# A change to a kernel

A Trainium2 kernel in Tile for eight cores. Each change is traced through the code before it is run; then its result is given, and at the end why.

## The inputs

From the reference program:

~~~python
D_MODEL = 1024
BATCH = 1
SEQ = 1024
DEPTH = 1
HEAD_DIM = 64
BLK = 128
A_GROUPS = ((128, 1), (512, 4), (2048, 16))
A_HEADS = 4
B_Q_HEADS = 8
B_KV_HEADS = 2
B_WINDOW = 128
C_HEADS = 4
N_BRANCH = 3
NUM_BUCKETS = 32
MAX_DISTANCE = max(w for w, _ in A_GROUPS)
D_FF = 4 * D_MODEL
CONV_WIDTH = 3
EPS = 1e-6
A_WIDTH = A_HEADS * HEAD_DIM
B_WIDTH = B_Q_HEADS * HEAD_DIM
C_WIDTH = C_HEADS * HEAD_DIM
B_GROUP = B_Q_HEADS // B_KV_HEADS
N_A_GROUP_HEADS = len(A_GROUPS) * A_HEADS
N_BIAS_HEADS = N_A_GROUP_HEADS + B_Q_HEADS
A_QKV_COLS = 3 * N_A_GROUP_HEADS * HEAD_DIM
B_Q_COLS = B_WIDTH
B_KV_COLS = 2 * B_KV_HEADS * HEAD_DIM
C_QKV_COLS = 3 * C_WIDTH
GATE_COLS = N_BRANCH * D_MODEL
OFF_B_Q = A_QKV_COLS
OFF_B_KV = OFF_B_Q + B_Q_COLS
OFF_C = OFF_B_KV + B_KV_COLS
OFF_GATE = OFF_C + C_QKV_COLS
IN_COLS = OFF_GATE + GATE_COLS
SCALE = HEAD_DIM ** -0.5
kernel_name = 'hybrid_dilated_swa_stickbreak_convffn'
_drawn_inputs = setup_float32
def setup_float32(seed: int = 0) -> dict:
    key = jax.random.key(0)
    ks = jax.random.split(key, 17)
    def nrm(k, shape, scale):
        return jax.random.normal(k, shape, jnp.float32) * scale
    def gain(k):
        return 1.0 + nrm(k, (DEPTH, D_MODEL), 0.1)
    return {
        'x': nrm(ks[0], (BATCH, SEQ, D_MODEL), 1.0),
        'rel_bias': nrm(ks[1], (NUM_BUCKETS, N_BIAS_HEADS), 0.5),
        'attn_pre_norm': gain(ks[2]),
        'w_in': nrm(ks[3], (DEPTH, D_MODEL, IN_COLS), D_MODEL ** -0.5),
        'b_gate': nrm(ks[4], (DEPTH, N_BRANCH, D_MODEL), 0.1),
        'sinks': nrm(ks[5], (DEPTH, B_Q_HEADS), 0.5),
        'w_br_a': nrm(ks[6], (DEPTH, A_WIDTH, D_MODEL), A_WIDTH ** -0.5),
        'w_br_b': nrm(ks[7], (DEPTH, B_WIDTH, D_MODEL), B_WIDTH ** -0.5),
        'w_br_c': nrm(ks[8], (DEPTH, C_WIDTH, D_MODEL), C_WIDTH ** -0.5),
        'w_out': nrm(ks[9], (DEPTH, D_MODEL, D_MODEL), D_MODEL ** -0.5),
        'attn_post_norm': gain(ks[10]),
        'ffn_pre_norm': gain(ks[11]),
        'w_up': nrm(ks[12], (DEPTH, D_MODEL, 2 * D_FF), D_MODEL ** -0.5),
        'conv_w': nrm(ks[13], (DEPTH, CONV_WIDTH, 2 * D_FF), CONV_WIDTH ** -0.5),
        'conv_b': nrm(ks[14], (DEPTH, 2 * D_FF), 0.02),
        'w_down': nrm(ks[15], (DEPTH, D_FF, D_MODEL), D_FF ** -0.5),
        'ffn_post_norm': gain(ks[16]),
    }
def setup_float32(seed=0):
    import zlib
    import numpy as np
    out = dict(_drawn_inputs(seed))
    spreads = {}
    factors = {'sinks': 8.0, 'conv_b': 3.48}
    for name, (base, spread) in spreads.items():
        noise = np.random.default_rng([zlib.crc32(name.encode()), seed]).standard_normal(out[name].shape)
        drawn = base * np.exp(spread * noise) if base else spread * noise
        out[name] = __import__('jax').numpy.asarray(drawn.astype(out[name].dtype))
    for name, factor in factors.items():
        out[name] = (out[name] * factor).astype(out[name].dtype)
    return out
def setup_inputs():
    return {k: jnp.asarray(v).astype(jnp.bfloat16) for k, v in setup_float32(0).items()}
~~~

## The kernel

This version passes the check below.

~~~python
import numpy as np
import ml_dtypes
from concourse import mybir
import concourse.bass as bass
from concourse.libnrt import PhysicalAddress, logical_to_physical_core_id
from concourse.kernels.custom_comms.operand import get_peer_info
BF = mybir.dt.bfloat16
F32 = mybir.dt.float32
AF = mybir.ActivationFunctionType
OP = mybir.AluOpType
AX = mybir.AxisListType
GROUPS = [list(range(8))]
NEG = -1e30
EPS = 1e-6
def input_shard_spec():
    return {}
def _bucket(dist):
    nf = np.maximum(dist, 1).astype(np.float32)
    ratio = np.log(nf / np.float32(16)) / np.float32(np.log(2048 / 16)) * np.float32(16)
    large = np.minimum(16 + ratio.astype(np.int32), 31)
    return np.where(dist < 16, dist, large)
def _segment(dists, ok, mult=1):
    n = len(dists)
    m = np.zeros((33, n), np.float32)
    b = _bucket(np.maximum(dists * mult, 0))
    for i in range(n):
        m[b[i] if ok[i] else 32, i] = 1.0
    return m
def _onehots():
    y = np.arange(320)
    ev, od = 2 * (191 - y), 2 * (192 - y) - 1
    win = lambda d, hi: (d >= 0) & (d <= hi)
    segs = [_segment(ev, win(ev, 128)), _segment(od, win(od, 128))]
    z = np.arange(383)
    d1 = 255 - z
    segs.append(_segment(d1, win(d1, 128), 4))
    z = np.arange(255)
    d2 = 127 - z
    segs.append(_segment(d2 // 2, (d2 >= 0) & (d2 % 2 == 0), 16))
    z = np.arange(192)
    e, o = 2 * (127 - z), 2 * (128 - z) - 1
    segs += [_segment(e, win(e, 127)), _segment(o, win(o, 127))]
    offs = np.cumsum([0] + [s.shape[1] for s in segs])
    return np.concatenate(segs, 1), [int(v) for v in offs]
def kernel(tc, ins, outs):
    nc = tc.nc
    P = 128
    bf = ml_dtypes.bfloat16
    onehot, seg = _onehots()
    nx = onehot.shape[1]
    tau = np.concatenate([2 * np.arange(64), 2 * np.arange(64) + 1])
    ident = np.eye(P)
    anti = np.eye(P)[::-1]
    tri = -(tau[:, None] >= tau[None, :]).astype(np.float32)
    cm = np.zeros((2, P, 64), np.float32)
    for par in range(2):
        cm[par] = tau[:, None] < (2 * np.arange(64) + par)[None, :]
    fold = np.tile(np.eye(64), (2, 2))
    consts = np.concatenate([ident, anti, tri, -np.ones((P, P)), fold, np.tile(np.eye(32), (4, 4))], 1).astype(bf)
    c_dram = nc.inline_tensor(consts, name="kc_mats")
    oh_dram = nc.inline_tensor(onehot.astype(bf), name="kc_onehot")
    cm_dram = nc.inline_tensor(cm.astype(bf), name="kc_cmask")
    bias_dram = nc.dram_tensor("bias_vecs", [4, nx], BF)
    spid = nc.sync.partition_id()
    sh, sp_ = spid // 2, spid % 2
    gpid = nc.gpsimd.partition_id()
    allpid = nc.partition_id()
    gh, gp = gpid // 2, gpid % 2
    x = ins["x"][0]
    w_in = ins["w_in"][0].rearrange("(k p) c -> p k c", p=P)
    keep = tc.alloc_tile_pool(name="keep", bufs=1)
    cmat = keep.tile([P, 6 * P], BF, name="cmat")
    xall = keep.tile([P, 8, 1024], BF, name="xall", tag="big")
    wout = keep.tile([P, 8, 1024], BF, name="wout")
    wup = keep.tile([P, 8, 2, 512], BF, name="wup")
    wdown = keep.tile([P, 4, 1024], BF, name="wdown")
    gpost = keep.tile([P, 1024], BF, name="gpost")
    gffn = keep.tile([P, 1024], BF, name="gffn")
    gfin = keep.tile([P, 512], BF, name="gfin")
    gfin4 = keep.tile([P, 256], BF, name="gfin4")
    xown = keep.tile([P, 1024], BF, name="xown")
    small = keep.tile([P, 35], F32, name="small")
    convwf = small[:, 0:24].rearrange("p (j g f) -> p j g f", j=3, g=2)
    convbf = small[:, 24:32].rearrange("p (g f) -> p g f", g=2)
    got_o = keep.tile([P, 8, 128], BF, name="got_o")
    got_g = keep.tile([P, 8, 3, 128], BF, name="got_g")
    mhalf = keep.tile([P, 1], F32, name="mhalf")
    IDENT, ANTI, TRI, NONES = (cmat[:, i * P:(i + 1) * P] for i in range(4))
    fold = keep.tile([P, 2 * P], F32, name="fold")
    front = tc.alloc_tile_pool(name="front", bufs=1)
    watt = front.tile([P, 8, 15, 64], BF, name="watt")
    wgate = front.tile([P, 8, 3, 128], BF, name="wgate")
    hT = front.tile([P, 8, 1024], BF, name="hT")
    hTo = front.tile([P, 8, 512], BF, name="hTo")
    gpre = front.tile([P, 1024], BF, name="gpre")
    oh_sb = front.tile([33, nx], BF, name="oh_sb")
    tbl = front.tile([33, 4], BF, name="tbl")
    cmask = front.tile([P, 64], BF, name="cmask")
    nsink = front.tile([P, 1], F32, name="nsink")
    crow = front.tile([35, P], BF, name="crow")
    relb = front.tile([32, 20], BF, name="relb")
    sink8 = front.tile([P, 8], BF, name="sink8")
    cm2 = front.tile([P, 2, 64], BF, name="cm2")
    bgh = front.tile([P, 3], F32, name="bgh")
    kTf = {n: front.tile([P, 1024], BF, name="kTf" + n) for n in ("C", "0", "B")}
    qT = {n: front.tile([P, 512], BF, name="qT" + n) for n in ("C", "0", "1", "2")}
    kT = {n: front.tile([P, 512], BF, name="kT" + n) for n in ("1", "2")}
    qTB = front.tile([P, 1024], BF, name="qTB")
    for t in (kTf["C"], qT["C"], kTf["0"], qTB, kTf["B"]):
        nc.vector.memset(t[64:128, :], 0.0)
    for t in (qT["0"], qT["1"], qT["2"], kT["1"], kT["2"]):
        nc.gpsimd.memset(t[64:128, :], 0.0)
    xv = x.rearrange("(n i two) d -> n two i d", n=8, two=2)
    def load_x(i):
        nc.sync.dma_start(out=xall[:, i, :], in_=xv[i])
    def load_cols(dsts, base, step, mult):
        for g, dst in enumerate(dsts):
            nc.sync.dma_start(out=watt[:, :, dst, :],
                              in_=w_in[:, :, bass.ds(base + g * step + mult * 64, 64)])
    warm = front.tile([P, 1], F32, name="warm")
    nc.vector.memset(warm[:], 0.0)
    nc.scalar.activation(warm[:], warm[:], AF.Square)
    nc.scalar.dma_start(out=gpre[:], in_=ins["attn_pre_norm"][0:1, :].to_broadcast([P, 1024]))
    nc.scalar.dma_start(out=cmat[:], in_=c_dram[:, :])
    OC = 2304 + 512 + 256
    for i in range(4):
        load_x(i)
    load_cols((6,), 768, 256, sh)
    load_cols((7,), OC + 256, 256, sh)
    for i in range(4, 8):
        load_x(i)
    load_cols((3, ), OC, 256, sh)
    load_cols((2,), 512, 256, sh)
    load_cols((8,), 2304, 64, spid)
    nc.sync.dma_start(out=relb[:], in_=ins["rel_bias"][:, :])
    nc.sync.dma_start(out=oh_sb[:], in_=oh_dram[:, :])
    nc.sync.dma_start(out=cm2[:], in_=cm_dram[:, :, :].rearrange("o p c -> p o c"))
    nc.sync.dma_start(out=sink8[:], in_=ins["sinks"][0:1, :].to_broadcast([P, 8]))
    load_cols((9,), 2304 + 512, 64, spid // 4)
    load_cols((10,), 1536, 256, sh)
    load_cols((11,), 2304 + 512 + 128, 64, spid // 4)
    load_cols((12,), OC + 512, 256, sh)
    load_cols((0, 1), 0, 256, sh)
    load_cols((4, 5), 1024, 256, sh)
    load_cols((13, 14), 1792, 256, sh)
    nc.sync.dma_start(out=crow[32:35, :], in_=ins["b_gate"][0, :, bass.ds(spid * 128, 128)])
    for gv in range(2):
        for j in range(3):
            nc.sync.dma_start(out=crow[8 * j + 4 * gv:8 * j + 4 * gv + 4, :], in_=ins["conv_w"][0, j, bass.ds(gv * 4096 + spid * 512, 512)].rearrange("(f p) -> f p", p=P))
        nc.sync.dma_start(out=crow[24 + 4 * gv:28 + 4 * gv, :], in_=ins["conv_b"][0, bass.ds(gv * 4096 + spid * 512, 512)].rearrange("(f p) -> f p", p=P))
    def late_loads():
        for br in range(3):
            nc.sync.dma_start(out=wgate[:, :, br, :],
                              in_=w_in[:, :, bass.ds(3840 + (0, 2, 1)[br] * 1024 + spid * 128, 128)])
    nc.vector.memset(tbl[32:33, :], NEG)
    nc.vector.memset(mhalf[:], -0.5)
    pspool = tc.alloc_tile_pool(name="ps", bufs=1, space=bass.MemoryType.PSUM)
    def ps_tr():
        return pspool.tile([P, 1024], BF, name="ps_tr", tag="tr", bufs=2)
    def ps_mm():
        return pspool.tile([P, 512], F32, name="ps_mm", tag="mm", bufs=2)
    def ps_g():
        return pspool.tile([P, 512], F32, name="ps_g", tag="g", bufs=1)
    def ps_s():
        return pspool.tile([P, 512], F32, name="ps_s", tag="s", bufs=2)
    def ps_o():
        return pspool.tile([P, 512], F32, name="ps_o", tag="o", bufs=1)
    def rstd_of(ssq, out):
        nc.vector.tensor_scalar(ssq, ssq, EPS, None, OP.add)
        nc.gpsimd.tensor_tensor(out, ssq, mhalf[:], OP.pow)
    xns = {}
    vall = front.tile([P, 8, 3, P], BF, name="vall")
    v1 = front.tile([P, 4, P], BF, name="v1")
    v2 = front.tile([P, 4, P], BF, name="v2")
    def ones(i):
        for t in {4: (vall[:, 0:2],), 5: (vall[:, 2:4],), 6: (vall[:, 4:6],), 7: (vall[:, 6:8], v1[:], v2[:])}.get(i, ()):
            cols = t[..., 64:128]
            first = cols[0:1, 0, 0, 0:1] if len(cols.shape) == 4 else cols[0:1, 0, 0:1]
            nc.gpsimd.tensor_copy(first, hTo[0:1, 0, i * 64:i * 64 + 1])
            nc.gpsimd.memset(cols, 1.0)
    def norm(i):
        ssq = front.tile([P, 1], F32, name="ssq", tag="ssq", bufs=4)
        rs = front.tile([P, 1], F32, name="rs", tag="rs", bufs=4)
        jk = front.tile([P, 1024], BF, name="junk", tag="junk", bufs=1)
        nc.scalar.activation(jk[:], xall[:, i, :], AF.Square, scale=1.0 / 32, accum_out=ssq[:])
        rstd_of(ssq[:], rs[:])
        xn = front.tile([P, 1024], BF, name="xn", tag="xn", bufs=4)
        nc.vector.tensor_tensor(xn[:], xall[:, i, :], gpre[:], OP.mult)
        nc.vector.tensor_scalar(xn[:], xn[:], rs[:], None, OP.mult)
        xns[i] = xn
    def tposed(i):
        xn = xns.pop(i)
        with tc.high_priority():
            pt = ps_tr()
            for k in range(8):
                nc.tensor.transpose(pt[:, k * P:(k + 1) * P], xn[:, k * P:(k + 1) * P], IDENT)
            src = pt[:].rearrange("p (k t) -> p k t", k=8)
            (nc.scalar.copy if i % 2 else nc.vector.tensor_copy)(hT[:, :, i * P:(i + 1) * P], src)
        nc.gpsimd.tensor_copy(hTo[:, :, i * 64:(i + 1) * 64], hT[:, :, bass.ds(gp * 64 + i * 128, 64)])
        ones(i)
    def norm_tiles(a, b):
        for i in range(a, b):
            norm(i)
            if i > a:
                tposed(i - 1)
        tposed(b - 1)
    def wpair(k, a):
        return watt[:, k, a:a + 2, :].rearrange("p a c -> p (a c)")
    def proj_pair(a, own, half, outa, outb, sa=1.0, sb=1.0):
        pm = ps_mm()
        for k in range(8):
            rhs = hTo[:, k, :] if own else hT[:, k, half * 512:(half + 1) * 512]
            nc.tensor.matmul(pm[:], lhsT=wpair(k, a), rhs=rhs, start=(k == 0), stop=(k == 7))
        nc.scalar.activation(outa[0:64], pm[0:64, :], AF.Copy, scale=sa)
        if sb == 1.0:
            nc.vector.tensor_copy(outb[0:64], pm[64:128, :])
        else:
            nc.vector.tensor_scalar(outb[0:64], pm[64:128, :], sb, None, OP.mult)
    hs = lambda t, h: t[:, h * 512:(h + 1) * 512]
    def vtile(i):
        pm = ps_g() if i % 2 else ps_mm()
        for k in range(8):
            nc.tensor.matmul(pm[:, 0:192], lhsT=hT[:, k, i * P:(i + 1) * P], rhs=watt[:, k, 10:13, :], start=(k == 0), stop=(k == 7))
        nc.vector.tensor_copy(vall[:, i, :, 0:64], pm[:, 0:192].rearrange("p (a c) -> p a c", a=3))
    send_o = front.tile([P, 8, 128], BF, name="send_o")
    send_g = front.tile([P, 8, 3, 128], BF, name="send_g")
    def to_slots(dst, src, h):
        if h == 0:
            d = dst.rearrange("p (t s) (two j) -> p two t s j", s=2, two=2)
            r = src.rearrange("p (t two s i) -> p two t s i", two=2, s=2, i=32)
            return [(d[:, par, :, :, 0:32], r[:, par]) for par in range(2)]
        d = dst.rearrange("p (t s) (two j) -> p two t s j", s=4, two=2)
        r = src.rearrange("p (g t two s i) -> p g two t s i", g=2, two=2, s=4, i=16)
        return [(d[:, par, :, :, 32 + 16 * g:48 + 16 * g], r[:, g, par]) for g in range(2) for par in range(2)]
    def own_slots(dst, src):
        return [(dst[:, :, 0:32], src[:, 0:256].rearrange("p (s i) -> p s i", s=8)),
                (dst[:, :, 32:64].rearrange("p s (g i) -> p g s i", g=2),
                 src[:, 256:512].rearrange("p (g s i) -> p g s i", g=2, s=8))]
    def gates():
        for br in range(3):
            for h in range(2):
                pm = ps_g()
                for k in range(8):
                    nc.tensor.matmul(pm[:], lhsT=wgate[:, k, br, :], rhs=hT[:, k, h * 512:(h + 1) * 512], start=(k == 0), stop=(k == 7))
                    yield
                th = front.tile([P, 512], F32, name="th", tag="th", bufs=2)
                nc.scalar.activation(th[:], pm[:], AF.Tanh, bias=bgh[:, br:br + 1], scale=0.5)
                for d, r in to_slots(send_g[:, :, br, :], th[:], h):
                    nc.gpsimd.tensor_scalar(d, r, 0.5, 0.5, OP.mult, OP.add)
    gate_steps = gates()
    def pull(n):
        for _ in range(n):
            next(gate_steps, None)
    norm_tiles(0, 4)
    proj_pair(6, False, 0, hs(kTf["0"], 0), hs(kTf["C"], 0))
    proj_pair(8, False, 0, hs(qTB, 0), hs(kTf["B"], 0), 0.125, 1.0)
    for m in range(3):
        nc.gpsimd.tensor_copy(tbl[0:32, m:m + 1], relb[:, bass.ds(gh + 4 * m, 1)])
    nc.gpsimd.tensor_copy(tbl[0:32, 3:4], relb[:, bass.ds(gpid + 12, 1)])
    bv = front.tile([4, nx], BF, name="bv")
    for c0 in range(0, nx, 512):
        n = min(512, nx - c0)
        pb = ps_s()
        nc.tensor.matmul(pb[0:4, 0:n], lhsT=tbl[0:33, :], rhs=oh_sb[0:33, c0:c0 + n], start=True, stop=True)
        nc.scalar.copy(bv[:, c0:c0 + n], pb[0:4, 0:n])
    nc.sync.dma_start(out=bias_dram[:, :], in_=bv[:])
    h0 = front.tile([P, 3, 2, 64], BF, name="h0")
    h1 = front.tile([P, 256], BF, name="h1")
    h2 = front.tile([P, 128], BF, name="h2")
    hB = front.tile([P, 2, 2, 64], BF, name="hB")
    def hankel(row, off, np_, dims):
        base = bias_dram[row:row + 1, :]
        return bass.AP(tensor=base.tensor, offset=row * nx + off, ap=[[1, np_]] + dims)
    def hankel_dyn(row, off_expr, np_, dims, lim):
        v = bias_dram[row:row + 1, bass.ds(off_expr, lim)]
        return bass.AP(tensor=v.tensor, offset=v.offset, ap=[[1, np_]] + dims)
    nc.sync.dma_start(out=h0[:, :, 0, :], in_=hankel_dyn(0, sp_ * 320, P, [[64, 3], [1, 64]], 319))
    nc.sync.dma_start(out=h0[:, :, 1, :], in_=hankel_dyn(0, 321 - sp_ * 321, P, [[64, 3], [1, 64]], 319))
    nc.sync.dma_start(out=h1[:], in_=hankel(1, seg[2], P, [[1, 256]]))
    nc.sync.dma_start(out=h2[:], in_=hankel(2, seg[3], P, [[1, 128]]))
    sE, sO = seg[4], seg[5]
    nc.sync.dma_start(out=hB[0:64, :, 0, :], in_=hankel(3, sO, 64, [[64, 2], [1, 64]]))
    nc.sync.dma_start(out=hB[0:64, :, 1, :], in_=hankel(3, sE, 64, [[64, 2], [1, 64]]))
    nc.sync.dma_start(out=hB[64:128, :, 0, :], in_=hankel(3, sE, 64, [[64, 2], [1, 64]]))
    nc.sync.dma_start(out=hB[64:128, :, 1, :], in_=hankel(3, sO + 1, 64, [[64, 2], [1, 64]]))
    late_loads()
    norm_tiles(4, 8)
    nc.gpsimd.tensor_copy(cmask[:], cm2[:, bass.ds(gp, 1), :].rearrange("p o c -> p (o c)"))
    nc.gpsimd.tensor_scalar(nsink[:], sink8[:, bass.ds(gpid, 1)], -1.0, None, OP.mult)
    proj_pair(6, False, 1, hs(kTf["0"], 1), hs(kTf["C"], 1))
    pc = ps_tr()
    nc.tensor.transpose(pc[:, 0:35], crow[:], IDENT[0:35, 0:35])
    nc.vector.tensor_copy(small[:], pc[:, 0:35])
    for br in range(3):
        o = 32 + (0, 2, 1)[br]
        nc.vector.tensor_scalar(bgh[:, br:br + 1], small[:, o:o + 1], 0.5, None, OP.mult)
    proj_pair(2, True, 0, qT["2"][:], qT["C"][:], 0.125, 0.125)
    zoff = [0]
    for j in range(8):
        zoff.append(zoff[-1] + 512 - 64 * j)
    hi = front.tile([P, zoff[8]], BF, name="hi")
    lo = front.tile([P, zoff[8]], BF, name="lo")
    for j in range(8):
        n = 512 - 64 * j
        z = ps_s()
        nc.tensor.matmul(z[:, 0:n], lhsT=kTf["C"][:, j * P:(j + 1) * P], rhs=qT["C"][:, 64 * j:512], start=True, stop=True)
        s = slice(zoff[j], zoff[j] + n)
        spf = front.tile([P, 512], F32, name="spf", tag="spf", bufs=2)
        nc.scalar.activation(spf[:, 0:n], z[:, 0:n], AF.Softplus)
        nc.vector.tensor_tensor(spf[:, 0:64], spf[:, 0:64], cmask[:], OP.mult)
        nc.vector.tensor_copy(hi[:, s], spf[:, 0:n])
        nc.gpsimd.tensor_tensor(lo[:, s], spf[:, 0:n], hi[:, s], OP.subtract)
    proj_pair(0, True, 0, qT["0"][:], qT["1"][:], 0.125, 0.125)
    proj_pair(4, True, 0, kT["1"][:], kT["2"][:])
    proj_pair(8, False, 1, hs(qTB, 1), hs(kTf["B"], 1), 0.125, 1.0)
    for i in range(8):
        vtile(i)
    pm = ps_mm()
    hTov = lambda k: hTo[:, k, :]
    for r in range(2):
        for b in range(2):
            u = r * 2 + b
            for k in range(8):
                nc.tensor.matmul(pm[:, u * 64:(u + 1) * 64], lhsT=hTo[:, k, 256 * b + r:256 * b + r + 255:2], rhs=watt[:, k, 13, :], start=(k == 0), stop=(k == 7))
    for u in range(4):
        for k in range(8):
            lhs = hTo[:, k, u:u + 509:4]
            nc.tensor.matmul(pm[:, 256 + u * 64:256 + (u + 1) * 64], lhsT=lhs, rhs=watt[:, k, 14, :], start=(k == 0), stop=(k == 7))
    nc.vector.tensor_copy(v1[:, :, 0:64], pm[:, 0:256].rearrange("p (a c) -> p a c", a=4))
    nc.vector.tensor_copy(v2[:, :, 0:64], pm[:, 256:512].rearrange("p (a c) -> p a c", a=4))
    wbr = keep.tile([P, 8, 1024], BF, name="wbr", tag="big")
    for t in (wbr[0:1, 0, 0:1], wout[0:1, 0, 0:1], wup[0:1, 0, 0, 0:1], wdown[0:1, 0, 0:1], gpost[0:1, 0:1], gffn[0:1, 0:1], gfin[0:1, 0:1], gfin4[0:1, 0:1], xown[0:1, 0:1]):
        nc.gpsimd.tensor_copy(t, wgate[0:1, 0, 2, 0:1])
    wb = {n: ins["w_br_" + n][0] for n in "abc"}
    nc.sync.dma_start(out=wbr[0:64, 0:4, :], in_=wb["a"].rearrange("(h q) d -> q h d", q=64))
    nc.sync.dma_start(out=wbr[0:64, 4:8, :], in_=wb["c"].rearrange("(h q) d -> q h d", q=64))
    nc.sync.dma_start(out=wbr[64:128, :, :], in_=wb["b"].rearrange("(h q) d -> q h d", q=64))
    nc.sync.dma_start(out=wout[:], in_=ins["w_out"][0].rearrange("(k p) d -> p k d", p=P))
    for t, n in ((gpost, "attn_post_norm"), (gffn, "ffn_pre_norm")):
        nc.sync.dma_start(out=t[:], in_=ins[n][0:1, :].to_broadcast([P, 1024]))
    for o, n, base in ((0, 64, 0), (64, 32, 512), (96, 32, 768)):
        nc.sync.dma_start(out=xown[o:o + n, :], in_=x[bass.ds(spid * n + base, n), :])
    for q in range(2):
        nc.sync.dma_start(out=gfin[q * 64:(q + 1) * 64, :], in_=ins["ffn_post_norm"][0:1, q * 512:(q + 1) * 512].to_broadcast([64, 512]))
    for q in range(4):
        nc.sync.dma_start(out=gfin4[q * 32:(q + 1) * 32, :], in_=ins["ffn_post_norm"][0:1, q * 256:(q + 1) * 256].to_broadcast([32, 256]))
    wu = ins["w_up"][0].rearrange("(k p) c -> p k c", p=P)
    for gv in range(2):
        nc.sync.dma_start(out=wup[:, :, gv, :], in_=wu[:, :, bass.ds(gv * 4096 + spid * 512, 512)])
    nc.sync.dma_start(out=wdown[:], in_=ins["w_down"][0, bass.ds(spid * 512, 512), :].rearrange("(f p) d -> p f d", p=P))
    negm = front.tile([P, 12], BF, name="negm")
    pA = {}
    q1v = lambda t, r, b: t[:, 256 * b + r:256 * b + r + 255:2]
    q2v = lambda t, u: t[:, u:u + 509:4]
    for j in range(4):
        lo_t = max(2 * j - 1, 0)
        nk = (2 * j + 2 - lo_t) * P
        ps = ps_s()
        nc.tensor.matmul(ps[:, 0:nk], lhsT=qT["0"][:, j * P:(j + 1) * P], rhs=kTf["0"][:, lo_t * P:lo_t * P + nk], start=True, stop=False)
        nc.tensor.matmul(ps[:, 0:nk], lhsT=ANTI, rhs=h0[:].rearrange("p a b c -> p (a b c)")[:, 384 - nk:384], start=False, stop=True)
        pull(3)
        nc.vector.tensor_reduce(negm[:, j:j + 1], ps[:, 0:nk], AX.X, OP.max, negate=True)
        pa = front.tile([P, 384], BF, name="pA0", tag="pA0", bufs=4)
        nc.scalar.activation(pa[:, 0:nk], ps[:, 0:nk], AF.Exp, bias=negm[:, j:j + 1])
        pA[j] = (pa, nk, [(vall[:, lo_t + c, 0, :]) for c in range(nk // P)])
    for r in range(2):
        for b in range(2):
            blk = 4 + 2 * r + b
            nk = P * (b + 1)
            ps = ps_s()
            for c in range(b + 1):
                nc.tensor.matmul(ps[:, c * P:(c + 1) * P], lhsT=q1v(qT["1"], r, b), rhs=q1v(kT["1"], r, c), start=True, stop=False)
                nc.tensor.matmul(ps[:, c * P:(c + 1) * P], lhsT=ANTI, rhs=h1[:, 256 - nk + c * P:256 - nk + (c + 1) * P], start=False, stop=True)
            pull(3)
            nc.vector.tensor_reduce(negm[:, blk:blk + 1], ps[:, 0:nk], AX.X, OP.max, negate=True)
            pa = front.tile([P, 256], BF, name="pA1", tag="pA1", bufs=4)
            nc.scalar.activation(pa[:, 0:nk], ps[:, 0:nk], AF.Exp, bias=negm[:, blk:blk + 1])
            pA[blk] = (pa, nk, [v1[:, 2 * r + c, :] for c in range(b + 1)])
    for u in range(4):
        blk = 8 + u
        ps = ps_s()
        nc.tensor.matmul(ps[:, 0:P], lhsT=q2v(qT["2"], u), rhs=q2v(kT["2"], u), start=True, stop=False)
        nc.tensor.matmul(ps[:, 0:P], lhsT=ANTI, rhs=h2[:], start=False, stop=True)
        pull(3)
        nc.vector.tensor_reduce(negm[:, blk:blk + 1], ps[:, 0:P], AX.X, OP.max, negate=True)
        pa = front.tile([P, 128], BF, name="pA2", tag="pA2", bufs=4)
        nc.scalar.activation(pa[:], ps[:, 0:P], AF.Exp, bias=negm[:, blk:blk + 1])
        pA[blk] = (pa, P, [v2[:, u, :]])
    def acols(t, blk):
        if blk < 4:
            return t[:, blk * P:(blk + 1) * P]
        if blk < 8:
            r, b = divmod(blk - 4, 2)
            return t[:, 256 * b + r:256 * b + r + 255:2]
        u = blk - 8
        return t[:, u:u + 509:4]
    negB = front.tile([P, 8], F32, name="negB")
    lB = front.tile([P, 8], F32, name="lB")
    eB = front.tile([P, 8], F32, name="eB")
    pB = front.tile([P, 8, 256], BF, name="pB")
    hBf = hB[:].rearrange("p a b c -> p (a b c)")
    for i in range(0, 8, 2):
        ps = ps_s()
        for o in range(2):
            t = i + o
            lo_t = max(t - 1, 0)
            nk = (t + 1 - lo_t) * P
            dst = ps[:, o * 256 + 256 - nk:o * 256 + 256]
            nc.tensor.matmul(dst, lhsT=qTB[:, t * P:(t + 1) * P], rhs=kTf["B"][:, lo_t * P:lo_t * P + nk], start=True, stop=False)
            nc.tensor.matmul(dst, lhsT=ANTI, rhs=hBf[:, 256 - nk:256], start=False, stop=True)
        pull(3)
        if i == 0:
            nc.vector.tensor_reduce(negB[:, 0:1], ps[:, 128:256], AX.X, OP.max, negate=True)
            nc.vector.tensor_reduce(negB[:, 1:2], ps[:, 256:512], AX.X, OP.max, negate=True)
        else:
            nc.vector.tensor_reduce(negB[:, i:i + 2], ps[:].rearrange("p (a c) -> p a c", a=2), AX.X, OP.max, negate=True)
        nc.vector.tensor_scalar(negB[:, i:i + 2], negB[:, i:i + 2], nsink[:], None, OP.min)
        for o in range(2):
            t = i + o
            c0 = 128 if t == 0 else 0
            nc.scalar.activation(pB[:, t, c0:256], ps[:, o * 256 + c0:o * 256 + 256], AF.Exp, bias=negB[:, t:t + 1], accum_out=lB[:, t:t + 1])
    sinkf = front.tile([P, 1], F32, name="sinkf")
    nc.vector.tensor_scalar(sinkf[:], nsink[:], -1.0, None, OP.mult)
    nc.scalar.activation(eB[:], negB[:], AF.Exp, bias=sinkf[:])
    nc.vector.tensor_tensor(lB[:], lB[:], eB[:], OP.add)
    nc.vector.reciprocal(lB[:], lB[:])
    pull(100)
    with tc.collective(replica_groups=GROUPS, shared_outs=[got_g[:]], sems=1, stream="gates") as cc:
        i1 = cc.remote_dma_broadcast_einops(got_g[:].rearrange("p r b t -> p r (b t)"), send_g[:].rearrange("p s b t -> p s (b t)"), remote_sem=cc.sems[0], rearrange="R p S c -> S p R c")
        cc.wait_inc(cc.sems[0], i1, acquire=[got_g[:]])
    mrow = front.tile([1, 512], BF, name="mrow")
    for g in range(3):
        pr = ps_mm()
        for blk in range(4 * g, 4 * g + 4):
            nc.tensor.matmul(acols(pr[0:1, :], blk), lhsT=negm[:, blk:blk + 1], rhs=IDENT, start=True, stop=True)
        if g == 0:
            nc.vector.tensor_copy(mrow[:], pr[0:1, :])
        else:
            nc.vector.tensor_tensor(mrow[:], pr[0:1, :], mrow[:], OP.min)
    oneb = front.tile([1, 1], BF, name="oneb")
    nc.vector.memset(oneb[:], 1.0)
    pb = ps_mm()
    for blk in range(12):
        nc.tensor.matmul(pb[:, blk:blk + 1], lhsT=acols(mrow[0:1, :], blk), rhs=oneb[0:1, 0:1], start=True, stop=True)
    cA = front.tile([P, 12], F32, name="cA")
    nc.vector.tensor_tensor(cA[:], pb[:, 0:12], negm[:], OP.subtract)
    nc.scalar.activation(cA[:], cA[:], AF.Exp)
    oA = ps_o()
    ptile, nslot = None, 0
    todo = []
    def flush():
        nonlocal ptile, todo
        if not todo:
            return
        pts = front.tile([P, 1024], BF, name="pts", tag="pts", bufs=2)
        n = len(todo) * P
        if flush.alt:
            nc.scalar.copy(pts[:, 0:n], ptile[:, 0:n])
        else:
            nc.vector.tensor_copy(pts[:, 0:n], ptile[:, 0:n])
        flush.alt = not flush.alt
        for s, fn in enumerate(todo):
            fn(pts[:, s * P:(s + 1) * P])
        ptile, todo = None, []
    flush.alt = False
    def push(src, fn):
        nonlocal ptile
        if ptile is None:
            ptile = ps_tr()
        s = len(todo)
        nc.tensor.transpose(ptile[:, s * P:(s + 1) * P], src, IDENT)
        todo.append(fn)
        if len(todo) == 8:
            flush()
    for blk in range(12):
        pa, nk, vs = pA[blk]
        nc.vector.tensor_scalar(pa[:, 0:nk], pa[:, 0:nk], cA[:, blk:blk + 1], None, OP.mult)
        for c, v in enumerate(vs):
            def fn(pt, blk=blk, c=c, v=v, last=(c == len(vs) - 1)):
                nc.tensor.matmul(acols(oA[:, :], blk), lhsT=v, rhs=pt, start=(blk == 0 and c == 0), stop=(blk == 11 and last), skip_group_check=True)
            push(pa[:, c * P:(c + 1) * P], fn)
    flush()
    rl = front.tile([64, 512], F32, name="rl")
    for half in range(2):
        oB = ps_mm()
        flush.alt = True
        for t in range(4 * half, 4 * half + 4):
            if half == 0:
                nc.vector.reciprocal(rl[:, t * P:(t + 1) * P], oA[64:128, t * P:(t + 1) * P])
            c0 = 128 if t == 0 else 0
            nc.vector.tensor_scalar(pB[:, t, c0:256], pB[:, t, c0:256], lB[:, t:t + 1], None, OP.mult)
            cs = [1] if t == 0 else [0, 1]
            for c in cs:
                def fn(pt, t=t, c=c, first=(c == cs[0]), oB=oB):
                    q = (t % 4) * P
                    nc.tensor.matmul(oB[:, q:q + P], lhsT=vall[:, t - 1 + c, 1, :], rhs=pt, start=first, stop=(c == 1))
                push(pB[:, t, c * P:(c + 1) * P], fn)
        flush()
        for n, (d, r) in enumerate(to_slots(send_o[64:128, :, :], oB[0:64, :], half)):
            (nc.vector.tensor_copy, nc.scalar.copy)[n % 2](d, r)
    for (d, r), (_, w) in zip(own_slots(send_o[0:64, :, 0:64], oA[0:64, :]), own_slots(send_o[0:64, :, 0:64], rl[:])):
        nc.vector.tensor_tensor(d, r, w, OP.mult)
    oC = ps_g()
    for j in range(8):
        n = 512 - 64 * j
        z = ps_s()
        s = slice(zoff[j], zoff[j] + n)
        nc.tensor.matmul(z[:, 0:n], lhsT=kTf["C"][:, j * P:(j + 1) * P], rhs=qT["C"][:, 64 * j:512], start=True, stop=False)
        nc.tensor.matmul(z[:, 0:n], lhsT=TRI, rhs=hi[:, s], start=False, stop=False)
        nc.tensor.matmul(z[:, 0:n], lhsT=TRI, rhs=lo[:, s], start=False, stop=(j == 7))
        for jj in range(j + 1, 8):
            nn = 512 - 64 * jj
            nc.tensor.matmul(z[:, n - nn:n], lhsT=NONES, rhs=hi[:, zoff[jj]:zoff[jj] + nn], start=False, stop=(jj == 7))
        wt = front.tile([P, 512], BF, name="wt", tag="wt", bufs=2)
        nc.scalar.activation(wt[:, 0:n], z[:, 0:n], AF.Exp)
        nc.vector.tensor_tensor(wt[:, 0:64], wt[:, 0:64], cmask[:], OP.mult)
        nc.tensor.matmul(oC[:, 64 * j:512], lhsT=vall[:, j, 2, :], rhs=wt[:, 0:n], start=(j == 0), stop=(j == 7))
    for d, r in own_slots(send_o[0:64, :, 64:128], oC[0:64, :]):
        nc.scalar.copy(d, r)
    idle = ps_s()
    for _ in range(7):
        nc.tensor.matmul(idle[0:64, :], lhsT=wt[:, 0:64], rhs=kTf["C"][:, 0:512], start=True, stop=True)
    with tc.collective(replica_groups=GROUPS, shared_outs=[got_o[:]], sems=1) as cc:
        i2 = cc.remote_dma_broadcast_einops(got_o[:], send_o[:], remote_sem=cc.sems[0], rearrange="R p S c -> S p R c")
        cc.wait_inc(cc.sems[0], i2, acquire=[got_o[:]])
    pspool.release()
    front.release()
    back = tc.alloc_tile_pool(name="back", bufs=1, reuse_waits="tile")
    epsc = back.tile([P, 1], F32, name="epsc")
    dum = back.tile([P, 4], F32, name="dum")
    nc.vector.memset(epsc[:], EPS)
    nc.scalar.activation(dum[:, 0:1], got_o[:, 0, 0:1], AF.Sqrt, scale=0.0, bias=epsc[:])
    ps2 = tc.alloc_tile_pool(name="ps2", bufs=1, space=bass.MemoryType.PSUM, reuse_waits="tile")
    NP = 4
    KP = 8 // NP
    hfa = [back.tile([P, 8, KP, 128], BF, name=f"hfa{q}") for q in range(NP)]
    pay = [back.tile([P, KP, 128], BF, name=f"pay{q}") for q in range(NP)]
    x2 = back.tile([P, 1024], F32, name="x2")
    nc.vector.tensor_copy(fold[:], cmat[:, 4 * P:6 * P])
    for t in (xown, gpost, gffn, gfin, gfin4):
        nc.vector.tensor_copy(dum[:, 3:4], t[:, 0:1])
    mT = back.tile([P, 8, 128], BF, name="mT")
    tg = back.tile([P, 8, 3, 128], BF, name="tg")
    def finish_merge(kk, ms):
        ks = slice(2 * kk, 2 * kk + 2)
        nat = mT[:, ks, :].rearrange("p o (i two) -> p o two i", two=2)
        two = lambda a: a.rearrange("p o (two i) -> p o two i", two=2)
        nc.vector.tensor_tensor(nat, two(ms[:]), two(tg[:, ks, 2, :]), OP.add)
    ph = [ps2.tile([P, 512], F32, name=f"ph{d}", tag=f"h{d}", bufs=1) for d in range(2)]
    def out_proj(ks, dh):
        for k in ks:
            nc.tensor.matmul(ph[dh][:], lhsT=mT[:, k, :], rhs=wout[:, k, dh * 512:(dh + 1) * 512], start=(k == 0), stop=(k == 7))
    mss = []
    for kk in range(4):
        pac = ps2.tile([P, 2, 2, 128], F32, name="pac", tag="m", bufs=2)
        pbb = ps2.tile([P, 2, 128], F32, name="pbb", tag="mb", bufs=2)
        for o in range(2):
            kc = slice((2 * kk + o) * P, (2 * kk + o + 1) * P)
            for r in range(8):
                br, h = divmod(r, 4)
                rhs = got_o[0:64, 2 * h:2 * h + 2, br * 64:br * 64 + 64]
                nc.tensor.matmul(pac[:, o, br, :], lhsT=wbr[0:64, r, kc], rhs=rhs, start=(h == 0), stop=(h == 3))
                nc.tensor.matmul(pbb[:, o, :], lhsT=wbr[64:128, r, kc], rhs=got_o[64:128, r, :], start=(r == 0), stop=(r == 7))
        ks = slice(2 * kk, 2 * kk + 2)
        nc.vector.tensor_tensor(tg[:, ks, 0:2, :], pac[:], got_g[:, ks, 0:2, :], OP.mult)
        nc.vector.tensor_tensor(tg[:, ks, 2, :], pbb[:], got_g[:, ks, 2, :], OP.mult)
        ms = back.tile([P, 2, 128], BF, name="ms", tag="msum", bufs=2)
        nc.vector.tensor_tensor(ms[:], tg[:, ks, 0, :], tg[:, ks, 1, :], OP.add)
        mss.append(ms)
        if kk:
            finish_merge(kk - 1, mss[kk - 1])
        if kk > 1:
            for dh in range(2):
                out_proj((2 * kk - 4, 2 * kk - 3), dh)
    finish_merge(3, mss[3])
    out_proj((4, 5), 0)
    out_proj((4,), 1)
    out_proj((6, 7), 0)
    out_proj((5, 6, 7), 1)
    jk1 = back.tile([P, 1024], BF, name="jk1")
    jk2 = back.tile([P, 1024], BF, name="jk2")
    st = back.tile([P, 8], F32, name="st")
    hg = back.tile([P, 1024], F32, name="hg")
    idle = ps2.tile([P, 512], F32, name="idle", tag="idle", bufs=1)
    def hold_clock(after, n):
        for _ in range(n):
            nc.tensor.matmul(idle[:], lhsT=after, rhs=wup[:, 0, 0, :], start=True, stop=True)
    def rstd2(c):
        nc.scalar.activation(st[:, c + 3:c + 4], st[:, c + 1:c + 2], AF.Sqrt, bias=st[:, c + 2:c + 3])
        nc.vector.reciprocal(st[:, c + 3:c + 4], st[:, c + 3:c + 4])
        return st[:, c + 3:c + 4]
    H = [slice(0, 512), slice(512, 1024)]
    for d in (0, 1):
        nc.scalar.activation(jk1[:, H[d]], ph[d][:], AF.Square, scale=1.0 / 32, accum_out=st[:, d:d + 1])
        if d == 0:
            nc.scalar.activation(st[:, 2:3], st[:, 0:1], AF.Identity, bias=epsc[:])
            hold_clock(jk1[:, 0:P], 4)
        nc.vector.tensor_tensor(hg[:, H[d]], ph[d][:], gpost[:, H[d]], OP.mult)
    rs = rstd2(0)
    for d in (0, 1):
        nc.vector.scalar_tensor_tensor(x2[:, H[d]], hg[:, H[d]], rs, xown[:, H[d]], OP.mult, OP.add)
        nc.scalar.activation(jk2[:, H[d]], x2[:, H[d]], AF.Square, scale=1.0 / 32, accum_out=st[:, 4 + d:5 + d])
        if d == 0:
            nc.scalar.activation(st[:, 6:7], st[:, 4:5], AF.Identity, bias=epsc[:])
            hold_clock(jk2[:, 0:P], 4)
    for d in (0, 1):
        nc.vector.tensor_tensor(hg[:, H[d]], x2[:, H[d]], gffn[:, H[d]], OP.mult)
    rs = rstd2(4)
    hf = back.tile([P, 1024], BF, name="hf")
    pts = [ps2.tile([P, 1024 if tag != "mb" else 512], BF, name="pt2", tag=tag, bufs=bufs) for tag, bufs in (("m", 2), ("m", 2), ("mb", 2), ("pt2", 1))]
    with tc.collective(replica_groups=GROUPS, shared_outs=[t[:] for t in hfa], sems=NP) as cc:
        for q in range(NP):
            cs = slice(q * KP * P, (q + 1) * KP * P)
            nc.vector.tensor_scalar(hf[:, cs], hg[:, cs], rs, None, OP.mult)
            for k in range(q * KP, (q + 1) * KP):
                nc.tensor.transpose(pts[q][:, (k % KP) * P:(k % KP + 1) * P], hf[:, k * P:(k + 1) * P], IDENT)
            (nc.scalar.copy if q % 2 == 0 else nc.vector.tensor_copy)(pay[q][:], pts[q][:, 0:KP * P].rearrange("p (k t) -> p k t", k=KP))
            inc = cc.remote_dma_broadcast_einops(hfa[q][:].rearrange("p r k t -> p r (k t)"), pay[q][:].rearrange("p k t -> p (k t)"), remote_sem=cc.sems[q], repeat="R p c -> S p R c")
        hold_clock(pay[1][:, 0, :], 4)
        hold_clock(pay[3][:, 0, :], 3)
        for q in range(NP):
            cc.wait_inc(cc.sems[q], inc, acquire=[hfa[q][:]])
    nc.scalar.activation(dum[:, 1:2], pay[2][:, 0, 0:1], AF.Gelu_apprx_tanh)
    TG = ((0, 64, 2), (64, 32, 4), (96, 32, 4))
    x2g = []
    for g, (o, n, np_) in enumerate(TG):
        w = 1024 // np_
        t = back.tile([P, w], F32, name=f"x2g{g}")
        nc.gpsimd.tensor_copy(t[:, 0:1], pay[3][:, 0, 0:1])
        for q in range(np_):
            nc.scalar.copy(t[q * n:(q + 1) * n, :], x2[o:o + n, q * w:(q + 1) * w])
        x2g.append(t)
    ps2.release()
    ps3 = tc.alloc_tile_pool(name="ps3", bufs=1, space=bass.MemoryType.PSUM, reuse_waits="tile")
    act = [back.tile([P, 4, 8 * n], BF, name=f"act{g}") for g, (o, n, _) in enumerate(TG)]
    prev = back.tile([P, 2, 8, 2], F32, name="prev")
    def up(g, between=None):
        o, n, _ = TG[g]
        N = 8 * n
        def mm(pu, f, gv, k):
            nc.tensor.matmul(pu[:, 0:N], lhsT=wup[:, k, gv, f * P:(f + 1) * P], rhs=hfa[k // KP][:, :, k % KP, o:o + n], start=(k == 0), stop=(k == 7))
        def new():
            return ps3.tile([P, 512], F32, name="pu", tag="u", bufs=6)
        early = {(f, gv): new() for f in range(3) for gv in range(2)} if g == 0 else {}
        late = {}
        for q in range(NP):
            for (f, gv), pu in early.items():
                for k in range(q * KP, (q + 1) * KP):
                    mm(pu, f, gv, k)
        for f in range(4):
            acc = {}
            for gv in range(2):
                pu = early.get((f, gv))
                if pu is None:
                    pu = late.get((f, gv)) or new()
                    for k in range(8):
                        mm(pu, f, gv, k)
                a = back.tile([P, 512], F32, name="acc", tag="acc", bufs=4)
                w = [convwf[:, j, gv, f:f + 1] for j in range(3)]
                nc.scalar.activation(a[:, 0:N], pu[:, 0:N], AF.Identity, bias=convbf[:, gv, f:f + 1], scale=w[2])
                if g < 2:
                    nc.scalar.copy(prev[:, g, 2 * f + gv, :], pu[:, N - 2:N])
                nc.vector.scalar_tensor_tensor(a[:, 1:N], pu[:, 0:N - 1], w[1], a[:, 1:N], OP.mult, OP.add)
                nc.vector.scalar_tensor_tensor(a[:, 2:N], pu[:, 0:N - 2], w[0], a[:, 2:N], OP.mult, OP.add)
                if g > 0:
                    pv = prev[:, g - 1, 2 * f + gv, :]
                    nc.vector.scalar_tensor_tensor(a[:, 0:1], pv[:, 1:2], w[1], a[:, 0:1], OP.mult, OP.add)
                    nc.vector.scalar_tensor_tensor(a[:, 0:2], pv, w[0], a[:, 0:2], OP.mult, OP.add)
                acc[gv] = a
            ge = back.tile([P, 512], BF, name="ge", tag="ge", bufs=2)
            nc.scalar.activation(ge[:, 0:N], acc[0][:, 0:N], AF.Gelu_apprx_tanh)
            (nc.vector if g == 2 else nc.gpsimd).tensor_tensor(act[g][:, f, :], ge[:, 0:N], acc[1][:, 0:N], OP.mult)
            if between and f == 1:
                late[3, 0] = new()
                between(late[3, 0])
    yp = [back.tile([P, 8, 8 * n], BF, name=f"yp{g}") for g, (o, n, q) in enumerate(TG)]
    yg = [back.tile([P, 8, 8 * n], BF, name=f"yg{g}") for g, (o, n, q) in enumerate(TG)]
    fall = [back.tile([P, 8, 1024 // q], BF, name=f"fall{g}") for g, (o, n, q) in enumerate(TG)]
    tick = [0]
    def down(g):
        o, n, np_ = TG[g]
        N = 8 * n
        per = 512 // N
        dst = yp[g][:].rearrange("p s (j q t) -> p s j q t", q=np_, t=n)
        for k0 in range(0, 8, per):
            py = ps3.tile([P, 512], F32, name="py", tag="u", bufs=6)
            for b in range(per):
                k = k0 + b
                for f in range(4):
                    nc.tensor.matmul(py[:, b * N:(b + 1) * N], lhsT=wdown[:, f, k * P:(k + 1) * P], rhs=act[g][:, f, :], start=(f == 0), stop=(f == 3))
            cp = nc.vector.tensor_copy if g and tick[0] % 2 else nc.scalar.copy
            q, j = divmod(k0, 8 // np_)
            if per == 1:
                cp(dst[:, :, j, q, :], py[:].rearrange("p (s t) -> p s t", s=8))
            else:
                cp(dst[:, :, j:j + per, q, :].rearrange("p s j t -> p j s t"), py[:].rearrange("p (j s t) -> p j s t", j=per, s=8))
            tick[0] += 1
    def last(g, pf=None):
        o, n, np_ = TG[g]
        w = 1024 // np_
        if pf is None:
            pf = ps3.tile([P, 512], F32, name="pf", tag="f", bufs=1)
        for j in range(w // P):
            for r in range(8):
                nc.tensor.matmul(pf[:, j * P:(j + 1) * P], lhsT=yg[g][:, r, j * P:(j + 1) * P], rhs=IDENT, start=(r == 0), stop=(r == 7))
        sq = back.tile([P, 2], F32, name="sq", tag="sq", bufs=2)
        nc.scalar.activation(jk2[:, 0:w], pf[:, 0:w], AF.Square, scale=1.0 / 32, accum_out=sq[:, 0:1])
        pq = ps3.tile([P, 1], F32, name="pq", tag="q", bufs=1)
        fm = fold[:, 0:P] if np_ == 2 else fold[:, P:2 * P]
        nc.tensor.matmul(pq[:], lhsT=fm, rhs=sq[:, 0:1], start=True, stop=True)
        if g == 0:
            nc.vector.tensor_scalar(sq[:, 1:2], pq[:], EPS, None, OP.add)
            nc.gpsimd.tensor_tensor(sq[:, 1:2], sq[:, 1:2], mhalf[:], OP.pow)
        else:
            nc.scalar.activation(sq[:, 1:2], pq[:], AF.Sqrt, bias=epsc[:])
            nc.vector.reciprocal(sq[:, 1:2], sq[:, 1:2])
        fo = back.tile([P, 512], F32, name="fo", tag="fo", bufs=2)
        nc.vector.tensor_tensor(fo[:, 0:w], pf[:, 0:w], (gfin if np_ == 2 else gfin4)[:], OP.mult)
        nc.vector.scalar_tensor_tensor(fall[g][:, 0, :], fo[:, 0:w], sq[:, 1:2], x2g[g][:], OP.mult, OP.add)
    def rank_address(arm, r):
        lc = arm.logical - arm.logical % 8 + r
        return PhysicalAddress.from_phys(logical_to_physical_core_id(lc, arm.node_id_4), node_id=arm.node_id_4)
    def partials(cc, g):
        inc = cc.remote_dma_broadcast_einops(yg[g][:], yp[g][:], remote_sem=cc.sems[g], rearrange="R p S c -> S p R c")
        cc.wait_inc(cc.sems[g], inc, acquire=[yg[g][:]])
    def to_root(cc, g):
        for arm in tc.SwitchCoreId([mybir.EngineType.Pool]):
            r = arm.logical % 8
            root = rank_address(arm, 0)
            if r == 0:
                total = sum(bin(get_peer_info(rank_address(arm, q), root).peer_dma_mask).count("1") for q in range(1, 8))
                cc.wait_inc(cc.sems[3 + g], total, acquire=[fall[g][:]])
            else:
                to = get_peer_info(arm.pa, root)
                cc.remote_dma(fall[g][:, r, :], fall[g][:, 0, :], remote_sem=cc.sems[3 + g], pid=to.peer_pid, routing_id=to.peer_routing_id, dma_engine_mask=to.peer_dma_mask)
        o, n, np_ = TG[g]
        w = 1024 // np_
        rows = outs[0][0][(0, 512, 768)[g]:(512, 768, 1024)[g], :].rearrange("(r i) d -> i r d", i=n)
        queues, me = ((nc.sync, nc.scalar), allpid) if g == 2 else ((nc.sync,), spid)
        with tc.If(me == 0):
            for q in range(np_):
                queues[q % len(queues)].dma_start(out=rows[:, :, q * w:(q + 1) * w], in_=fall[g][q * n:(q + 1) * n, :, :])
    with tc.collective(replica_groups=GROUPS, shared_outs=[t[:] for t in yg + fall], sems=6) as cc:
        up(0)
        up(1)
        down(0)
        partials(cc, 0)
        up(2, between=lambda pf: last(0, pf))
        to_root(cc, 0)
        nc.scalar.activation(dum[:, 2:3], act[2][:, 3, 0:1], AF.Sqrt, scale=0.0, bias=epsc[:])
        down(1)
        partials(cc, 1)
        down(2)
        partials(cc, 2)
        last(1)
        to_root(cc, 1)
        idle = ps3.tile([P, 512], F32, name="idle3", tag="u", bufs=6)
        for _ in range(5):
            nc.tensor.matmul(idle[:], lhsT=jk2[:, 0:P], rhs=wup[:, 0, 0, :], start=True, stop=True)
        last(2)
        to_root(cc, 2)
    ps3.release()
    back.release()
    keep.release()
~~~

## The check

Each version is built for the chip and then run in the instruction-level simulator with its race detector on. The run must end, and the outputs must be finite and agree with the reference within bounds. A version can fail by a data race, a semaphore race, a deadlock, NaN or inf, wrong values, a read of memory that it has not written, or a refusal by the build. The simulator fills memory that was never written with NaN and refuses most reads of bytes that still belong to an earlier tile. Tile gives a tile its slot at its first write; tiles of one tag take their slots in the order in which the code first writes them, while other ready work may be reordered; a deadlock over slots is found when the kernel is built.

## Change 1, to the kernel above

~~~diff
--- before.py
+++ after.py
@@ -195,7 +195,7 @@
             for k in range(8):
                 nc.tensor.transpose(pt[:, k * P:(k + 1) * P], xn[:, k * P:(k + 1) * P], IDENT)
             src = pt[:].rearrange("p (k t) -> p k t", k=8)
-            (nc.scalar.copy if i % 2 else nc.vector.tensor_copy)(hT[:, :, i * P:(i + 1) * P], src)
+            (nc.scalar.copy if i > 4 and i % 2 else nc.vector.tensor_copy)(hT[:, :, i * P:(i + 1) * P], src)
         nc.gpsimd.tensor_copy(hTo[:, :, i * 64:(i + 1) * 64], hT[:, :, bass.ds(gp * 64 + i * 128, 64)])
         ones(i)
     def norm_tiles(a, b):
@@ -511,9 +511,9 @@
         for jj in range(j + 1, 8):
             nn = 512 - 64 * jj
             nc.tensor.matmul(z[:, n - nn:n], lhsT=NONES, rhs=hi[:, zoff[jj]:zoff[jj] + nn], start=False, stop=(jj == 7))
-        wt = front.tile([P, 512], BF, name="wt", tag="wt", bufs=2)
+        wt = front.tile([P, 512], BF, name="wt", tag="wt", bufs=4)
         nc.scalar.activation(wt[:, 0:n], z[:, 0:n], AF.Exp)
-        nc.vector.tensor_tensor(wt[:, 0:64], wt[:, 0:64], cmask[:], OP.mult)
+        nc.gpsimd.tensor_tensor(wt[:, 0:64], wt[:, 0:64], cmask[:], OP.mult)
         nc.tensor.matmul(oC[:, 64 * j:512], lhsT=vall[:, j, 2, :], rhs=wt[:, 0:n], start=(j == 0), stop=(j == 7))
     for d, r in own_slots(send_o[0:64, :, 64:128], oC[0:64, :]):
         nc.scalar.copy(d, r)
~~~

### Trace

1. The hunks.
 - Hunk 1, `tposed`: the engine that copies `pt` (PSUM, tag "tr", bufs=2, bf16) into `hT[:, :, i*P:(i+1)*P]` changes for some i. No shape or index moves.
 - Hunk 2a: `wt` in `front`, tag "wt", bufs 2 to 4, shape [128, 512] bf16.
 - Hunk 2b: the mask multiply on `wt[:, 0:64]` with `cmask` moves from `nc.vector` to `nc.gpsimd`.

2. Hunk 1 by hand. The condition `i > 4 and i % 2` gives ScalarE for i = 5, 7 and VectorE for 0, 1, 2, 3, 4, 6. Before, i = 1 and 3 were ScalarE. The expression parses as `(nc.scalar.copy if (i > 4 and i % 2) else nc.vector.tensor_copy)`, so both arms are callables with (out, in).

3. Is the copy legal on VectorE for i = 1, 3? The source is one PSUM tensor, `pt` viewed [128, 8, 128] bf16, and the destination is SBUF. VectorE already does the identical shape for i = 0, 2. PSUM reads of bf16 at element alignment are allowed. The one tensor input is far from the two-PSUM-input limit.

4. Ordering in hunk 1. The transposes write `pt`, the copy reads it, and `hTo[:, :, i*64:...]` reads `hT` at a register offset `gp*64 + i*128`. Could the changed engine leave a reader unordered? Tile traces each instruction's accesses and creates the semaphores, so the GpSimd reader of `hT` waits on VectorE instead of ScalarE. The "tr" slots rotate: tile 2 takes tile 0's slot after its copy; each copy depends only on its own transposes, which depend on `xn` from VectorE work traced earlier (`norm(i)` precedes `tposed(i-1)`). With VectorE in order, norm(2)'s second multiply needs `rs` from GpSimd, which needs `ssq` from ScalarE and `mhalf`. None of these needs the copy of tile 1, except through `xn` with bufs=4: xn4 reuses xn0's slot after transpose 0, which needs "tr" slot 0, first use. xn5 needs transpose 1, second slot. xn6 needs transpose 2, which needs copy 0, issued long before. No cycle appears.

5. Space of hunk 2a. Each `wt` is 512 × 2 = 1024 bytes per partition, so two more add 2048 bytes. Is there room? Totals of `keep`, in bytes: cmat 1536, the "big" slot 16384, wout 16384, wup 16384, wdown 8192, gpost 2048, gffn 2048, gfin 1024, gfin4 512, xown 2048, small about 140, got_o 2048, got_g 6144, mhalf small, fold 1024: about 76000.

6. `front`: watt 15360, wgate 6144, hT 16384, hTo 8192, gpre 2048, oh_sb 2 × nx. Segments are 320+320+383+255+192+192 = 1662, so 3324, and bv another 3324. kTf 6144, qT 4096, kT 2048, qTB 2048, crow/cm2/cmask/relb about 700. vall 6144, v1 and v2 2048, junk 2048, xn 8192, send_o 2048, send_g 6144, th 4096, h0..hB about 2050. hi and lo: 512+448+...+64 = 2304 columns, 4608 each, 9216. spf 4096, pA0 3072, pA1 2048, pA2 1024, pB 4096, mrow 1024, pts 4096, rl 2048, wt 2048 before. Small ones take perhaps 1500 with padding. The sum is near 131000.

7. Together about 207000 bytes against about 208 KiB = 212992. That leaves under 6 KiB, so the estimate needs tightening. Exact `front` running sum: 15360, 21504, 37888, 46080, 48128, 51452 (oh_sb), 54776 (bv), 60920, 65016, 67064, 69112 (qTB), 75256 (vall), 77304, 79352 (junk), 87544 (xn), 89592, 95736 (send_g), 99832 (th), then h0 768, h1 512, h2 256, hB 512: 101880; hi/lo 111096; spf 115192; pA 121336; pB 125432; mrow 126456; pts 130552; rl 132600; wt before 134648. Smalls: crow 256, cm2 256, cmask 128, relb 40, and about 25 tiles padded to at most 32 bytes each (ssq, rs, negm, negB, cA and others, cA and negm up to 64): about 1500. `front` is about 136150 before.

8. Exact `keep`: 1536+16384×3+8192+2048×2+1024+512+2048+160+2048+6144+32+1024 = 75968. Before: about 212100; after: about 214150. Against 212992 = 208 × 1024 this is over by about 1.1 KiB, and the old sum stands only about 0.9 KiB below. The 208 KiB rests on "≈208 KiB usable" after a 16 KiB DMA scratch carveout.

9. Checking the small tiles: tbl 32, nsink 32, sink8 32, bgh 32, warm 32, ssq 128, rs 128, negm 32, negB, lB, eB 96, sinkf 32, oneb 32, cA 64 = 672; with crow, cm2, cmask, relb(64) 704: 1376. `front` is 136024 before, total 211992, exactly 1000 bytes free. The two extra slots need 2048. `back` comes only after `front.release()`, so nothing is freed beforehand; `keep` and `front` coexist.

10. Hunk 2b for completeness: `wt` and `cmask` are SBUF, so GpSimd is legal, and Tile orders Exp, multiply, and matmul. The extra slots only loosen reuse.

11. Weighing: the copies and the GpSimd multiply close under Tile's dependencies. The deciding item is allocation: 214040 bytes wanted against 212992. The forecast is a build refusal for space, with doubt only in the exact usable limit.

Verdict before the run: the build refuses it (chance of passing: 25 in 100).

### Result

The version was refused by the build.

~~~text
ValueError: Not enough space for pool "front" with 134.84375 kb per partition, max_allocated=0 in MemoryType.SB. There was 133.65625 kb per partition left
Pool allocated at kernel.py:111
~~~

## Trying a fix

Steps 9 and 11 found this fault: pool "front" wants 134.84375 kb where 133.65625 kb is left, 1216 bytes too many, because of the 2048 added by `bufs=4` on `wt`. Three slots would still miss by 192 bytes, so `wt` should borrow the four dead "xn" slots.

~~~diff
--- before.py
+++ after.py
@@ -512,5 +512,5 @@
             nn = 512 - 64 * jj
             nc.tensor.matmul(z[:, n - nn:n], lhsT=NONES, rhs=hi[:, zoff[jj]:zoff[jj] + nn], start=False, stop=(jj == 7))
-        wt = front.tile([P, 512], BF, name="wt", tag="wt", bufs=4)
+        wt = front.tile([P, 512], BF, name="wt", tag="xn", bufs=4)
         nc.scalar.activation(wt[:, 0:n], z[:, 0:n], AF.Exp)
         nc.gpsimd.tensor_tensor(wt[:, 0:64], wt[:, 0:64], cmask[:], OP.mult)
~~~

Dropping tag "wt" removes 4096 bytes, so `front` should need 130.84375 kb of 133.65625 kb. Each `xn` slot holds 2048 bytes and each `wt` 1024. All eight `xn` tiles are transposed before the first `wt` is written, so the rotation closes no cycle. The remaining risk is the mixed shapes under one tag, which "m" already uses, and a fault in the moved copies or the GpSimd multiply that the refusal hid; both look ordered. Chance of passing: 90 in 100.

The patched version passed the check.

The patch cures the fault for the check: the four `wt` slots, the VectorE copies and the GpSimd multiply all stay. It gives up only the separate storage of `wt`, which now waits for the last uses of the `xn` tiles. Tag "pA0", widened to 1024 bytes a slot, would also fit by count, untried. The run tested the hunks together, none alone, and the patched version was not run on a chip.

## Why change 1 failed

A pool must fit in what the pools still allocated leave of SBUF; the rule comes from the message, the sizes from the code. `keep` is released last and `front.release()` comes before `back`, so these two pools must fit together. Before the change the kernel needed 132.84375 kb for `front`, and the 832 bytes left over were what protected it.

On a chip. The build refuses this version, so no program exists and nothing reaches a chip.

The trace in hindsight. Steps 8 and 9 decided it: 2048 extra bytes against less than 1 KiB free.

False counts: step 6, "The sum is near 131000", is 136032; step 7, "Together about 207000 bytes", is 212000. Step 9, "`front` is 136024", leaves `oh_sb` and `bv` at 3324 where padding gives 3328 each; "exactly 1000 bytes free" is 832. Step 11, "214040 bytes wanted against 212992", is 214048 against 212832.

The limit rested on the approximate 208 KiB in the SBUF page of the Trainium skill; with `keep` at 75968, the message implies 160 bytes less, which the printed code does not explain. The result settles the doubt left over the usable limit. The pass of the patched version supports steps 2 to 4 and the GpSimd multiply of step 10. It also agrees with that step's remark on the extra slots, though there they are the slots of `xn`.

To carry over. When a change makes a pool larger, by more `bufs`, a wider tile or a new tag, add up in bytes, with padding, all the pools allocated at the same time, and compare the added bytes with the margin left.
